# A change to a kernel

A Trainium2 kernel in Tile for eight cores. Each change is traced through the code before it is run; then its result is given, and at the end why.

## The inputs

From the reference program:

~~~python
D_MODEL = 1024
BATCH = 1
SEQ = 1024
DEPTH = 1
EPS = 1e-6
A_WIDTH = 768
A_GROUPS = 4
A_GROUP_DIM = A_WIDTH // A_GROUPS
CHUNK = 128
B_PATTERNS = ((128, 1), (512, 4), (2048, 16))
B_GROUPS = len(B_PATTERNS)
B_HEADS_PER_GROUP = 4
B_HEADS = B_GROUPS * B_HEADS_PER_GROUP
B_HEAD_DIM = 64
B_QKV_WIDTH = B_HEADS * B_HEAD_DIM
B_OUT_WIDTH = B_HEADS_PER_GROUP * B_HEAD_DIM
BLOCK = 128
MEM_LEN = 256
M_HEADS = 4
M_HEAD_DIM = 128
M_WIDTH = M_HEADS * M_HEAD_DIM
N_BRANCHES = 3
REL_BUCKETS = 32
REL_MAX_DISTANCE = 2048
IN_SIZES = (A_WIDTH, A_WIDTH, A_WIDTH,
            B_QKV_WIDTH, B_QKV_WIDTH, B_QKV_WIDTH, B_OUT_WIDTH,
            M_WIDTH, M_WIDTH,
            N_BRANCHES * D_MODEL)
IN_TOTAL = sum(IN_SIZES)
kernel_name = "hybrid_sgu_dilated_memory_block"
_first_inputs = setup_float32
_narrow_inputs = setup_float32
~~~

The reference program's inputs, by name, type and shape, before any split over the cores:

~~~text
x: bfloat16 [1, 1024, 1024]
mem: bfloat16 [1, 256, 1024]
norm_w: bfloat16 [1024]
w_in: bfloat16 [1024, 8960]
gate_b: bfloat16 [3, 1024]
a_v_norm_w: bfloat16 [768]
a_v_norm_b: bfloat16 [768]
a_spatial_w: bfloat16 [4, 128, 128]
a_spatial_b: bfloat16 [4, 128]
b_q_norm_w: bfloat16 [64]
b_k_norm_w: bfloat16 [64]
rel_bias: bfloat16 [32, 12]
mem_norm_w: bfloat16 [1024]
m_w_kv: bfloat16 [1024, 1024]
m_q_norm_w: bfloat16 [128]
m_k_norm_w: bfloat16 [128]
proj_a: bfloat16 [768, 1024]
proj_b: bfloat16 [256, 1024]
proj_m: bfloat16 [512, 1024]
w_out: bfloat16 [1024, 1024]
~~~

## The kernel

This version passes the check below.

~~~python
import math
import ml_dtypes
import numpy as np
import concourse.bass as bass
from concourse import mybir
from concourse.libnrt import (
    TRN2_NUM_CORES_PER_NODE,
    PhysicalAddress,
    get_dma_mask_from_physical,
    logical_to_physical_core_id,
)
from concourse.kernels.custom_comms.operand import DstId, remote_transfer
BF = mybir.dt.bfloat16
F32 = mybir.dt.float32
ACT = mybir.ActivationFunctionType
ALU = mybir.AluOpType
AX = mybir.AxisListType
GROUPS = [list(range(8))]
EPS = 1e-6
NEG = -1e30
LW = 384
def input_shard_spec():
    t = ("core_a", "core_b")
    return {
        "x": (None, t, None),
        "gate_b": (None, "hbm"),
        "a_v_norm_w": ("hbm",),
        "a_v_norm_b": ("hbm",),
        "a_spatial_w": ("hbm", None, None),
        "a_spatial_b": ("hbm", None),
        "m_w_kv": (None, ("core_a", "core_b", "hbm")),
        "proj_a": (None, "hbm"),
        "proj_b": (None, "hbm"),
        "proj_m": (None, "hbm"),
        "w_out": (None, "hbm"),
    }
def bucket_of(dist):
    d = np.asarray(dist)
    df = np.maximum(d, 1).astype(np.float32)
    large = 16 + (
        np.log(df / np.float32(16)).astype(np.float32) / np.float32(math.log(2048 / 16)) * np.float32(16)
    ).astype(np.int32)
    return np.where(d < 16, d, np.minimum(large, 31))
def bias_onehot():
    oh = np.zeros((33, 3, LW), np.float32)
    for i in range(LW):
        diff = 255 - i
        for kind in range(3):
            ok = diff >= 0 and (diff <= 128 if kind < 2 else diff % 4 == 0)
            if ok:
                oh[int(bucket_of(diff * (1 if kind == 0 else 4))), kind, i] = 1.0
            else:
                oh[32, kind, i] = NEG
    return oh.reshape(33, 3 * LW).astype(ml_dtypes.bfloat16)
def const_table():
    ident = np.eye(128, dtype=np.float32)
    bd = np.kron(np.eye(2), np.ones((64, 64))).astype(np.float32)
    perm = np.zeros((2, 2, 128, 128), np.float32)
    for n in range(2):
        for p in range(128):
            tok = 128 * n + p
            r, i = tok % 4, tok // 4
            perm[n, r // 2, p, (r % 2) * 64 + i] = 1.0
    e = np.zeros((128, 3, 128), np.float32)
    e[0, 0, :] = 1
    e[0, 1, :64] = 1
    e[32, 1, 64:] = 1
    e[32, 2, :] = 1
    causal = (np.arange(128)[:, None] <= np.arange(128)[None, :]).astype(np.float32)
    cols = [ident, bd, np.ones((128, 128), np.float32), causal]
    cols += [perm[n, t] for n in range(2) for t in range(2)]
    cols += [e.reshape(128, 384), ident[::-1]]
    return np.concatenate(cols, 1).astype(ml_dtypes.bfloat16)
def halo_mask():
    m = np.zeros((8, 128, 3), np.float32)
    m[0:4, :, 0] = math.sqrt(128.0)
    m[4:8, :, 1] = 1.0
    m[0:2, :, 2] = NEG
    return m
def assign(masks, n):
    taken, out = 0, [0] * len(masks)
    for i in sorted(range(len(masks)), key=lambda i: bin(masks[i]).count("1")):
        eng = [e for e in range(16) if (masks[i] & ~taken) >> e & 1][:n]
        assert len(eng) == n
        for e in eng:
            out[i] |= 1 << e
        taken |= out[i]
    return out
class Sender:
    def __init__(self, tc, cc):
        self.tc, self.cc = tc, cc
    def __call__(self, *sends):
        for arm in self.tc.SwitchCoreId([mybir.EngineType.Pool], n=4 * TRN2_NUM_CORES_PER_NODE):
            r = arm.logical % 8
            base = arm.logical - r
            for sem, plan, n_eng, *local in sends:
                if plan is None:
                    self.cc.wait_inc(sem, 32, acquire_for_writing=n_eng, block_collective=True)
                    continue
                todo = plan(r)
                if len(todo[0]) == 4:
                    sem = todo[0][3]
                    todo = [todo[0][:3]]
                phys = [logical_to_physical_core_id(base + d, arm.node_id_4, trn_type="TRN2") for d, _, _ in todo]
                engs = assign([get_dma_mask_from_physical(arm.pa.phys, p) for p in phys], n_eng)
                pas = [PhysicalAddress.from_phys(p) for p in phys]
                if len(todo) == 1:
                    self.cc.remote_dma(
                        todo[0][1], todo[0][2], remote_sem=sem, pid=pas[0].pnc, routing_id=pas[0].rid,
                        dma_engine_mask=engs[0], local_sem=local[0] if local else None,
                    )
                else:
                    self.cc.remote_dma_fused([
                        remote_transfer(
                            dst_ids=[DstId(rid=pa.rid, pnc=pa.pnc)], dma_engine_mask=m, remote_sem=sem.sem,
                            src=src, dst=dst,
                        )
                        for pa, m, (_, dst, src) in zip(pas, engs, todo)
                    ])
def kernel(tc, ins, outs):
    nc = tc.nc
    consts = nc.inline_tensor(const_table(), name="const_tab")
    oh_d = nc.inline_tensor(bias_onehot(), name="bias_oh")
    hm_d = nc.inline_tensor(halo_mask(), name="halo_tab")
    with (
        tc.sbuf_pool(name="sb", bufs=1) as sb,
        tc.sbuf_pool(name="wk", bufs=2) as wk,
        tc.psum_pool(name="pm", bufs=4) as pm,
        tc.psum_pool(name="pb", bufs=2) as pb,
        tc.tile_pool(name="dr", bufs=1, space=bass.MemoryType.DRAM) as dr,
    ):
        def T(shape, dt=BF, name=None, tag=None):
            return sb.tile(shape, dt, name=name, tag=tag or name)
        R = {
            "KV": T([128, 4, 256], name="rKV"),
            "ST": T([128, 4], F32, name="rST"),
            "A": T([128, 4, 6, 64], name="rA"),
            "H": T([128, 2, 128], name="rH"),
            "O": T([128, 2, 3, 160], name="rO"),
            "YA": T([128, 3, 256], name="rYA"),
            "YBM": T([128, 3, 256], name="rYBM"),
            "M": T([128, 2, 4, 128], name="rM"),
            "Out": T([128, 2, 2, 8, 256], name="rOut"),
        }
        with tc.collective(replica_groups=GROUPS, shared_outs=[t[:] for t in R.values()], sems=15) as cc:
            with tc.manual_schedule():
                body(tc, nc, ins, outs[0], consts, oh_d, hm_d, wk, pm, pb, dr, T, cc, R)
def body(tc, nc, ins, out, consts, oh_d, hm_d, wk, pm, pb, dr, T, cc, R):
    send = Sender(tc, cc)
    V, A, P, G, S = nc.vector, nc.scalar, nc.tensor, nc.gpsimd, nc.sync
    sems = iter(cc.sems)
    w_in = ins["w_in"]
    rKV, rST, rA, rH, rO, rYA, rYBM, rM, rOut = (
        R[k] for k in ("KV", "ST", "A", "H", "O", "YA", "YBM", "M", "Out"))
    def psum(shape, dt=F32):
        return pm.tile(shape, dt, name="mm")
    def mm(o, l, r, start, stop):
        P.matmul(o, lhsT=l, rhs=r, start=start, stop=stop)
    big = []
    def load(dst, src, depth=3):
        ld = S.dma_start(out=dst, in_=src)
        if len(big) >= depth:
            tc.add_manual_dep(
                ld.ins, big[-depth].ins.name,
                mybir.DependencyInfo(mybir.DependencyClass.Sync, mybir.DependencyReason.DATA), reason="in flight")
        big.append(ld)
    A.preload_act_table_set("natural_log_exp_and_others")
    warm = T([128, 256], name="warm")
    V.memset(warm[:], 0.0)
    x_sb = T([128, 2, 1024], name="x_sb", tag="tA")
    for n, eng in ((0, S), (1, A)):
        eng.dma_start(out=x_sb[:, n], in_=ins["x"][0, n * 128:(n + 1) * 128, :])
    ct = T([128, 1536], name="ct")
    A.dma_start(out=ct[:, 0:128], in_=consts[:, 0:128])
    prx = T([8, 128], name="prx")
    A.dma_start(out=prx[:], in_=ins["norm_w"].rearrange("(k p) -> k p", p=128))
    pid = nc.partition_id()
    c = pid & 1
    wq12 = T([128, 8, 3, 256], name="wq12", tag="tD")
    def load12(kind):
        load(wq12[:, :, kind, :],
             w_in[:, bass.ds(2560 + kind * 768 + c * 256, 256)].rearrange("(k p) n -> p k n", p=128))
    wq0 = T([128, 8, 3, 128], name="wq0", tag="tE")
    def load0(kind):
        load(wq0[:, :, kind, :],
             w_in[:, bass.ds(2304 + kind * 768 + c * 128, 128)].rearrange("(k p) n -> p k n", p=128))
    load12(0)
    load12(1)
    S.dma_start(out=ct[:, 128:384], in_=consts[:, 128:384])
    load12(2)
    prm = T([4, 128], name="prm")
    for i, nm in ((0, "b_q_norm_w"), (1, "b_k_norm_w")):
        src = ins[nm][:]
        S.dma_start(out=prm[i:i + 1, :],
                    in_=bass.AP(tensor=src.tensor, offset=src.offset, ap=[[0, 1], [0, 2], [1, 64]]))
    load0(0)
    S.dma_start(out=prm[2:3, :], in_=ins["m_q_norm_w"].rearrange("(k p) -> k p", p=128))
    S.dma_start(out=prm[3:4, :], in_=ins["m_k_norm_w"].rearrange("(k p) -> k p", p=128))
    load0(1)
    rb = T([33, 6], name="rb")
    V.memset(rb[32:33], 1.0)
    S.dma_start(out=rb[0:32, 0:2], in_=ins["rel_bias"][:, bass.ds(c * 2, 2)])
    S.dma_start(out=rb[0:32, 2:6], in_=ins["rel_bias"][:, bass.ds(4 + c * 4, 4)])
    load0(2)
    oh = T([33, 2, LW], name="oh")
    S.dma_start(out=oh[:, 0], in_=oh_d[:, 0:LW])
    S.dma_start(out=oh[:, 1], in_=oh_d[:, bass.ds((c + 1) * LW, LW)])
    def wload(name, col, n, pieces=1, hook=None):
        t = T([128, 8, n], name=name)
        kk = 8 // pieces
        for i in range(pieces):
            load(t[:, i * kk:(i + 1) * kk],
                 w_in[i * kk * 128:(i + 1) * kk * 128, bass.ds(col, n)].rearrange("(k p) n -> p k n", p=128))
            if hook and i == 0:
                hook()
        return t
    w_mq = wload("w_mq", 4864 + c * 256, 256)
    cs = T([128, 3], F32, name="cs")
    S.dma_start(out=cs[:], in_=hm_d[bass.ds(pid, 1)].rearrange("a p k -> p (a k)"))
    isk, hm = cs[:, 0:2], cs[:, 2:3]
    mem_sb = T([128, 2, 1024], name="mem_sb", tag="tB")
    load(mem_sb[:], ins["mem"][0].rearrange("(n p) d -> p n d", p=128))
    memw = T([128, 8], name="memw")
    S.dma_start(out=memw[:], in_=ins["mem_norm_w"].rearrange("(p j) -> p j", j=8))
    wkv = T([128, 8, 128], name="wkv")
    load(wkv[:], ins["m_w_kv"].rearrange("(p j) n -> p j n", j=8))
    ld = dr.tile([6, LW], BF, name="ld")
    bt = T([128, 6, 256], name="bt")
    lb0 = T([2, LW], name="lb0")
    lb1 = T([4, LW], name="lb1")
    mh = T([128, 2], F32, name="mh")
    V.memset(mh[:], -0.5)
    epb = T([128, 3], F32, name="epb")
    V.memset(epb[:, 0:1], 64 * EPS)
    V.memset(epb[:, 1:2], 128 * EPS)
    V.memset(epb[:, 2:3], EPS)
    ident = ct[:, 0:128]
    bdiag = ct[:, 128:256]
    ones = ct[:, 256:384]
    causal = ct[:, 384:512]
    perm = [[ct[:, 512 + (n * 2 + t) * 128:640 + (n * 2 + t) * 128] for t in range(2)] for n in range(2)]
    flip = ct[:, 1408:1536]
    erow = [ct[:, 1024 + f * 128:1152 + f * 128] for f in range(3)]
    qp0 = T([128, 2, 256], name="qp0")
    qp12 = T([128, 2, 2, 256], name="qp12")
    vv = T([128, 2, 512], name="vv")
    va = T([128, 7, 2, 66], name="va")
    def keep_warm(n):
        wps = pb.tile([128, 256], F32, name="sp")
        for i in range(n):
            mm(wps[:], warm[:, 0:128], warm[:], True, True)
    keep_warm(11)
    def squares(src, n, ss):
        junk = wk.tile([128, 1024], BF, name="junk")
        V.scalar_tensor_tensor(junk[:, 0:512], src[:, n, 0:512], 1.0 / 1024, src[:, n, 0:512], op0=ALU.mult,
                               op1=ALU.mult, accum_out=ss[:, n, 0:1])
        A.activation(junk[:, 512:1024], src[:, n, 512:1024], ACT.Square, scale=1.0 / 32, accum_out=ss[:, n, 1:2])
        V.tensor_scalar(ss[:, n, 0:1], ss[:, n, 0:1], EPS, None, op0=ALU.add)
    def row_rstd(n, ss):
        A.activation(ss[:, n, 0:1], ss[:, n, 1:2], ACT.Ln, bias=ss[:, n, 0:1])
        A.activation(ss[:, n, 0:1], ss[:, n, 0:1], ACT.Exp, scale=-0.5)
    def row_diag(n, ss, dg):
        V.tensor_scalar(dg[:, n], ident, ss[:, n, 0:1], None, op0=ALU.mult)
    hT = T([128, 8, 256], name="hT")
    xss = T([128, 2, 2], F32, name="xss")
    dgx = T([128, 2, 128], name="dgx")
    pt = T([128, 8], F32, name="pt")
    def x_T(n):
        for kk in range(2):
            tp = pm.tile([128, 4, 128], F32, name="mm")
            for k4 in range(4):
                k = kk * 4 + k4
                mm(tp[:, k4], x_sb[:, n, k * 128:(k + 1) * 128], dgx[:, n], True, True)
            cut = 4 if kk == 0 else 0 if n == 0 else 2
            for k4 in range(cut, 4):
                k = kk * 4 + k4
                A.activation(hT[:, k, n * 128:(n + 1) * 128], tp[:, k4], ACT.Copy, scale=pt[:, k:k + 1])
            if cut:
                V.tensor_tensor(
                    hT[:, kk * 4:kk * 4 + cut, n * 128:(n + 1) * 128], tp[:, 0:cut],
                    pt[:, kk * 4:kk * 4 + cut].unsqueeze(2).to_broadcast([128, cut, 128]), op=ALU.mult)
    pp = pb.tile([128, 8], BF, name="tp")
    P.transpose(pp[:], prx[:], ident[0:8, 0:8])
    squares(x_sb, 0, xss)
    row_rstd(0, xss)
    squares(x_sb, 1, xss)
    row_diag(0, xss, dgx)
    row_rstd(1, xss)
    V.tensor_copy(pt[:], pp[:])
    x_T(0)
    row_diag(1, xss, dgx)
    x_T(1)
    keep_warm(6)
    for t in (qp0, qp12, vv):
        G.memset(t[:], 0.0)
    G.memset(va[:], 1.0)
    pn = T([128, 4], F32, name="pn")
    wkm = T([128, 1], F32, name="wkm")
    def head_params():
        pp = pb.tile([128, 4], BF, name="tp")
        P.transpose(pp[:], prm[:], ident[0:4, 0:4])
        V.tensor_copy(pn[:], pp[:])
        V.tensor_scalar(pn[:, 1:2], pn[:, 1:2], 8.0, None, op0=ALU.mult)
    def projT_steps(ps, w, col):
        for k in range(8):
            mm(ps, w[:, k, col * 128:(col + 1) * 128], hT[:, k], k == 0, k == 7)
            if k == 3:
                yield
    def projT(ps, w, col):
        for _ in projT_steps(ps, w, col):
            pass
    def rnorm(src, mat, eb, width):
        sq = wk.tile([128, 512], BF, name="sq")
        A.activation(sq[:, 0:width], src, ACT.Square)
        def rest():
            ssp = pb.tile([128, width], F32, name="sp")
            mm(ssp[:], mat, sq[:, 0:width], True, True)
            rr = wk.tile([128, 512], F32, name="rr")
            A.activation(rr[:, 0:width], ssp[:], ACT.Ln, bias=epb[:, eb:eb + 1])
            A.activation(rr[:, 0:width], rr[:, 0:width], ACT.Exp, scale=-0.5)
            return rr[:, 0:width]
        return rest
    sA = T([128, 4, 6, 64], name="sA")
    def to_sA(kind, ps, wcol, rr):
        for hp in range(2):
            V.scalar_tensor_tensor(
                sA[:, :, kind * 2 + hp, :], ps[:, hp].rearrange("p (i r) -> p r i", r=4), wcol,
                rr[:, hp * 256:(hp + 1) * 256].rearrange("p (i r) -> p r i", r=4), op0=ALU.mult, op1=ALU.mult)
    pq = []
    rest = []
    for kind in range(3):
        ps = psum([128, 2, 256])
        for hp in range(2):
            for k in range(8):
                mm(ps[:, hp], wq12[:, k, kind, hp * 128:(hp + 1) * 128], hT[:, k], k == 0, k == 7)
        pq.append(ps)
        if kind == 1:
            head_params()
        if kind > 0:
            to_sA(kind - 1, pq[kind - 1], pn[:, 0:1] if kind == 1 else pn[:, 1:2], rest[kind - 1]())
        if kind < 2:
            rest.append(rnorm(ps[:].rearrange("p a b -> p (a b)"), bdiag, 0, 512))
    A.activation(sA[:, :, 4, :], pq[2][:, 0].rearrange("p (i r) -> p r i", r=4), ACT.Copy)
    V.tensor_copy(sA[:, :, 5, :], pq[2][:, 1].rearrange("p (i r) -> p r i", r=4))
    s = next(sems)
    send((s, lambda r: [(2 * t + r % 2, rA[:, r // 2], sA[:, t]) for t in range(4)], 4))
    cc.wait_inc(s, 16, acquire=[rA[:]])
    lp0 = pb.tile([2, LW], F32, name="tp")
    mm(lp0[:], rb[:, 0:2], oh[:, 0], True, True)
    V.tensor_copy(lb0[:], lp0[:])
    lp1 = pb.tile([4, LW], F32, name="tp")
    mm(lp1[:], rb[:, 2:6], oh[:, 1], True, True)
    A.activation(lb1[:], lp1[:], ACT.Copy)
    def lb_store():
        S.dma_start(out=ld[0:2], in_=lb0[:])
        S.dma_start(out=ld[2:6], in_=lb1[:])
    w_av = wload("w_av", 768 + c * 384, 384, 2)
    w_au = wload("w_au", 0 + c * 384, 384, 2, lb_store)
    S.dma_start(out=ct[:, 384:1536], in_=consts[:, 384:1536])
    base = ld[0, :]
    S.dma_start(out=bt[:], in_=bass.AP(tensor=base.tensor, offset=base.offset, ap=[[1, 128], [LW, 6], [1, 256]]))
    prg = T([12, 128], name="prg")
    S.dma_start(out=prg[:], in_=ins["gate_b"].rearrange("b (m p) -> (b m) p", p=128))
    sw = T([128, 2, 128], name="sw")
    S.dma_start(out=sw[:], in_=ins["a_spatial_w"].rearrange("g t s -> t g s"))
    bs = T([128, 128], name="bs")
    G.memset(bs[:], 0.0)
    S.dma_start(out=bs[0:1, :], in_=ins["a_spatial_b"][0:1, :])
    S.dma_start(out=bs[32:33, :], in_=ins["a_spatial_b"][1:2, :])
    lnw = T([128, 384], name="lnw")
    lnb = T([128, 384], name="lnb")
    S.dma_start(out=lnw[:], in_=ins["a_v_norm_w"][:].partition_broadcast(128))
    S.dma_start(out=lnb[:], in_=ins["a_v_norm_b"][:].partition_broadcast(128))
    w_az = wload("w_az", 1536 + c * 384, 384, 2)
    w_bz = wload("w_bz", 4608 + c * 128, 128)
    w_mz = wload("w_mz", 5376 + c * 256, 256)
    w_g = [wload("w_g%d" % b, 5888 + b * 1024 + c * 512, 512, 2) for b in range(3)]
    def pload(t, src, kt):
        rows = kt // 2 * 128
        for half in range(2):
            off = (c if half == 0 else 1 - c) * rows
            load(t[:, half], src[bass.ds(off, rows), :].rearrange("(k p) n -> p k n", p=128))
        return t
    late = T([128, 8, 512], name="late_w", tag="tD")
    late2 = T([128, 3, 2, 512], name="late2_w", tag="tE")
    pa_w = pload(T([128, 2, 3, 512], name="pa_w"), ins["proj_a"], 6)
    pm_w = pload(late2[:, 0:2].rearrange("p a k n -> p a k n"), ins["proj_m"], 4)
    pb_w = pload(late2[:, 2:3].rearrange("p a (b k) n -> p (a b) k n", k=1), ins["proj_b"], 2)
    wo_w = pload(late[:].rearrange("p (a k) n -> p a k n", a=2), ins["w_out"], 8)
    xres = T([128, 2, 512], name="xres", tag="tA")
    load(xres[:], ins["x"][0, :, bass.ds(c * 512, 512)].rearrange("(n p) d -> p n d", p=128))
    mss = T([128, 2, 2], F32, name="mss")
    dgm = T([128, 2, 128], name="dgm")
    for n in range(2):
        squares(mem_sb, n, mss)
    k0 = T([128, 2, 2, 128], name="k0")
    ps = psum([128, 2, 256])
    for kind in range(2):
        for k in range(8):
            mm(ps[:, kind], wq0[:, k, kind, :], hT[:, k], k == 0, k == 7)
    rest0 = rnorm(ps[:].rearrange("p a b -> p (a b)"), bdiag, 0, 512)
    pv = psum([128, 256])
    for k in range(8):
        mm(pv[:], wq0[:, k, 2, :], hT[:, k], k == 0, k == 7)
    for n in range(2):
        row_rstd(n, mss)
        row_diag(n, mss, dgm)
    V.tensor_scalar(wkm[:], pn[:, 3:4], isk[:, 0:1], None, op0=ALU.mult)
    G.tensor_tensor(wkv[:], wkv[:], memw[:].unsqueeze(2).to_broadcast([128, 8, 128]), op=ALU.mult)
    psm = psum([128, 512])
    for h in range(2):
        projT(psm[:, h * 256:(h + 1) * 256], w_mq, h)
    restm = rnorm(psm[:], ones, 1, 512)
    memT = T([128, 8, 256], name="memT")
    def mem_T(n):
        mv_ = mem_sb[:, n].rearrange("p (q j) -> p j q", j=8)
        for kk in range(2):
            tp = pb.tile([128, 4, 128], F32, name="tp")
            for k4 in range(4):
                mm(tp[:, k4], mv_[:, kk * 4 + k4], dgm[:, n], True, True)
            dst = memT[:, kk * 4:kk * 4 + 4, n * 128:(n + 1) * 128]
            if kk:
                A.activation(dst, tp[:], ACT.Copy)
            else:
                V.tensor_copy(dst, tp[:])
    mem_T(0)
    mqT = T([128, 2, 256], name="mqT")
    V.scalar_tensor_tensor(mqT[:].rearrange("p a b -> p (a b)"), psm[:], pn[:, 2:3], restm(), op0=ALU.mult, op1=ALU.mult)
    mem_T(1)
    rr = rest0().rearrange("p (a b) -> p a b", a=2)
    A.activation(k0[:, :, 1, :], pv[:].rearrange("p (n t) -> p n t", n=2), ACT.Copy)
    V.scalar_tensor_tensor(
        k0[:, :, 0, :], ps[:, 1].rearrange("p (n t) -> p n t", n=2), pn[:, 1:2],
        rr[:, 1].rearrange("p (n t) -> p n t", n=2), op0=ALU.mult, op1=ALU.mult)
    for h in range(2):
        sl = slice(h * 64, h * 64 + 64)
        V.scalar_tensor_tensor(qp0[sl, h], ps[sl, 0], pn[sl, 0:1], rr[sl, 0], op0=ALU.mult, op1=ALU.mult)
    s = next(sems)
    send((s, lambda r: [((r + 2) % 8, rH[:], k0[:, 1])], 8))
    cc.wait_inc(s, 8, acquire=[rH[:]])
    gv = T([128, 2, 384], F32, name="gv")
    st = T([128, 4], F32, name="st")
    def proj_av(n):
        ps = psum([128, 384])
        for k in range(8):
            mm(ps[:], hT[:, k, n * 128:(n + 1) * 128], w_av[:, k], k == 0, k == 7)
        return ps
    for g in range(2):
        for h in range(2):
            sl = slice(h * 64, h * 64 + 64)
            V.tensor_copy(qp12[sl, g, h].rearrange("p (t i) -> p t i", t=4), rA[sl, :, g, :])
    vp = T([128, 2, 256], name="vp")
    for g in range(2):
        V.tensor_copy(vp[:, g].rearrange("p (t i) -> p t i", t=4), rA[:, :, 4 + g, :])
    bh = T([128, 2, 256], name="bh")
    def v_tiles(srcs, slot0):
        n = len(srcs)
        tp = pb.tile([128, n, 128], BF, name="tp")
        for i, s in enumerate(srcs):
            P.transpose(tp[:, i], s, ident)
        V.tensor_copy(va[:, slot0:slot0 + n, :, 0:64], tp[:].rearrange("p n (h d) -> p n h d", h=2))
    swT = T([128, 2, 128], name="swT")
    mv = T([128, 2, 2, 128], name="mv")
    gb = T([128, 12], F32, name="gb")
    def prep_b():
        v_tiles([vp[:, g, n * 128:(n + 1) * 128] for g in range(2) for n in range(2)], 3)
    def prep_0():
        V.tensor_scalar(bh[:, :, 0:128], bt[:, 0:2, 0:128], hm, None, op0=ALU.add)
        V.tensor_copy(bh[:, :, 128:256], bt[:, 0:2, 128:256])
        v_tiles([rH[:, 1], k0[:, 0, 1], k0[:, 1, 1]], 0)
    def prep_a():
        tp = pb.tile([128, 2, 128], BF, name="tp")
        for g in range(2):
            P.transpose(tp[:, g], sw[:, g], ident)
        V.tensor_tensor(swT[:], tp[:], causal.unsqueeze(1).to_broadcast([128, 2, 128]), op=ALU.mult)
        tp = pb.tile([128, 12], BF, name="tp")
        P.transpose(tp[:], prg[:], ident[0:12, 0:12])
        V.tensor_scalar(gb[:], tp[:], 0.5, None, op0=ALU.mult)
    def prep_m():
        tp = pb.tile([128, 2, 2, 128], BF, name="tp")
        for kt in range(2):
            for h in range(2):
                P.transpose(tp[:, kt, h], rKV[:, 2 + h, kt * 128:(kt + 1) * 128], ident)
        V.tensor_copy(mv[:], tp[:])
    pav = [proj_av(0)]
    kvp = psum([128, 256])
    for k in range(8):
        mm(kvp[:], wkv[:, k], memT[:, k], k == 0, k == 7)
    restk = rnorm(kvp[:], ones, 1, 256)
    pav.append(proj_av(1))
    sKV = T([128, 256], name="sKV")
    rr = restk()
    V.tensor_scalar(rr, rr, wkm[:], isk[:, 1:2], op0=ALU.mult, op1=ALU.add)
    V.tensor_tensor(sKV[:], kvp[:], rr, op=ALU.mult)
    s = next(sems)
    send((s, lambda r: [(2 * t + (r % 4) // 2, rKV[:, (r // 4) * 2 + r % 2], sKV[:]) for t in range(4)], 4))
    cc.wait_inc(s, 16, acquire=[rKV[:]])
    for n in range(2):
        A.activation(gv[:, n], pav[n][:], ACT.Gelu, accum_out=st[:, n:n + 1])
    uT = T([128, 3, 256], name="uT")
    ps = psum([128, 2, 256])
    projT(ps[:, 0], w_au, 0)
    prep_b()
    projT(ps[:, 1], w_au, 1)
    A.activation(uT[:, 0:2], ps[:], ACT.Gelu)
    prep_a()
    for n in range(2):
        junk = wk.tile([128, 1024], BF, name="junk")
        V.scalar_tensor_tensor(junk[:, 0:384], gv[:, n], 1.0, gv[:, n], op0=ALU.mult, op1=ALU.mult, accum_out=st[:, 2 + n:3 + n])
    s = next(sems)
    send((s, lambda r: [(r ^ 1, rST[:], st[:])], 16))
    cc.wait_inc(s, 16, acquire=[rST[:]])
    ps = psum([128, 256])
    projT(ps[:], w_au, 2)
    A.activation(uT[:, 2], ps[:], ACT.Gelu)
    A.preload_act_table_set("exp_and_others")
    def layer_norm():
        mom = T([128, 4], F32, name="mom")
        V.tensor_tensor(mom[:], st[:], rST[:], op=ALU.add)
        V.tensor_scalar(mom[:], mom[:], 1.0 / 768, None, op0=ALU.mult)
        var = T([128, 2], F32, name="var")
        V.scalar_tensor_tensor(var[:], mom[:, 0:2], -1.0, mom[:, 0:2], op0=ALU.mult, op1=ALU.mult)
        V.tensor_tensor(var[:], var[:], mom[:, 2:4], op=ALU.add)
        V.tensor_scalar(var[:], var[:], 0.0, EPS, op0=ALU.max, op1=ALU.add)
        G.tensor_tensor(var[:], var[:], mh[:], op=ALU.pow)
        yield
        for n in range(2):
            vn = wk.tile([128, 384], F32, name="vn")
            V.tensor_scalar(vn[:], gv[:, n], mom[:, n:n + 1], var[:, n:n + 1], op0=ALU.subtract, op1=ALU.mult)
            G.tensor_tensor(vn[:], vn[:], lnw[:], op=ALU.mult)
            for g in range(2):
                G.tensor_tensor(
                    vv[:, n, g * 320:g * 320 + 192], vn[:, g * 192:(g + 1) * 192], lnb[:, g * 192:(g + 1) * 192],
                    op=ALU.add)
            yield
    def unit(qs, ks, bias, vslots, dst):
        nk = len(ks)
        w = 128 * nk
        sp = pb.tile([128, 2, w], F32, name="sp")
        for h in range(2):
            for i, kx in enumerate(ks):
                mm(sp[:, h, i * 128:(i + 1) * 128], qs[h], kx, i == 0, False)
            mm(sp[:, h], flip, bias[h], False, True)
        V.reduce_max(dst[:, :, 65], sp[:], axis=AX.X, negate=True)
        nm = wk.tile([128, 2], F32, name="nm")
        V.tensor_copy(nm[:], dst[:, :, 65])
        pe = wk.tile([128, 2, w], BF, name="pe")
        for h in range(2):
            A.activation(pe[:, h], sp[:, h], ACT.Exp, bias=nm[:, h:h + 1])
        yield
        yield
        tp = pb.tile([128, 2, nk, 128], BF, name="tp")
        for h in range(2):
            for i in range(nk):
                P.transpose(tp[:, h, i], pe[:, h, i * 128:(i + 1) * 128], ident)
        pT = wk.tile([128, 2, nk, 128], BF, name="pT")
        V.tensor_copy(pT[:], tp[:])
        yield
        op = pb.tile([128, 2, 65], F32, name="sp")
        for h in range(2):
            for i in range(nk):
                mm(op[:, h], pT[:, h, i], va[:, vslots[i], h, 0:65], i == 0, i == nk - 1)
        V.tensor_copy(dst[:, :, 0:65], op[:])
        yield
    oS = T([128, 2, 2, 2, 66], name="oS")
    o0 = T([128, 2, 2, 66], name="o0")
    pTm = T([128, 2, 2, 2, 128], name="pTm")
    def unit12(g, n):
        return unit([qp12[:, g, h, n * 128:(n + 1) * 128] for h in range(2)],
                    [rA[:, 2 * i:2 * i + 2, 2 + g, :] for i in range(n + 1)],
                    [bt[:, 2 + 2 * g + h, 0 if n else 128:256] for h in range(2)],
                    [3 + g * 2 + i for i in range(n + 1)], oS[:, n, g])
    def unit0(n):
        return unit([qp0[:, h, n * 128:(n + 1) * 128] for h in range(2)],
                    [rH[:, 0] if n == 0 else k0[:, 0, 0], k0[:, n, 0]],
                    [(bh if n == 0 else bt)[:, h] for h in range(2)], [n, n + 1], o0[:, n])
    def unitM(n):
        sp = pb.tile([128, 2, 256], F32, name="sp")
        for h in range(2):
            mm(sp[:, h], mqT[:, h, n * 128:(n + 1) * 128], rKV[:, h], True, True)
        nm = wk.tile([128, 2], F32, name="nm")
        V.reduce_max(nm[:], sp[:], axis=AX.X, negate=True)
        pe = wk.tile([128, 2, 256], BF, name="pe")
        ll = wk.tile([128, 2], F32, name="ll")
        for h in range(2):
            A.activation(pe[:, h], sp[:, h], ACT.Exp, bias=nm[:, h:h + 1], accum_out=ll[:, h:h + 1])
        yield
        V.reciprocal(ll[:], ll[:])
        for h in range(2):
            V.tensor_scalar(pe[:, h], pe[:, h], ll[:, h:h + 1], None, op0=ALU.mult)
        yield
        tp = pb.tile([128, 2, 2, 128], BF, name="tp")
        for h in range(2):
            for i in range(2):
                P.transpose(tp[:, h, i], pe[:, h, i * 128:(i + 1) * 128], ident)
        V.tensor_copy(pTm[:, :, :, n, :], tp[:])
        yield
        yield
    Z = {}
    pending = []
    thg = T([128, 3, 4, 256], name="thg")
    uz = T([128, 3, 256], name="uz")
    yA = T([128, 3, 256], name="yA")
    yBM = T([128, 3, 256], name="yBM")
    yB, yM, rYB, rYM = yBM[:, 0:1], yBM[:, 1:3], rYBM[:, 0:1], rYBM[:, 1:3]
    def zpair(name, jobs):
        ps = psum([128, 2, 256])
        for j, (w, col) in enumerate(jobs):
            yield from projT_steps(ps[:, j], w, col)
            if j == 0:
                yield
        th = wk.tile([128, 2, 256], BF, name="th")
        A.activation(th[:], ps[:], ACT.Tanh, scale=0.5)
        Z[name] = T([128, 2, 256], name=name)
        def finish():
            V.scalar_tensor_tensor(Z[name][:], th[:], 1.0, ps[:], op0=ALU.add, op1=ALU.mult)
            if name == "z01":
                G.tensor_tensor(uz[:, 0:2], uT[:, 0:2], Z[name][:], op=ALU.mult)
            if name == "z2b":
                G.tensor_tensor(uz[:, 2], uT[:, 2], Z[name][:, 0], op=ALU.mult)
        pending.append(finish)
        yield
    def gate(b, n):
        ps = psum([128, 4, 128])
        for m in range(4):
            for k in range(8):
                mm(ps[:, m], w_g[b][:, k, m * 128:(m + 1) * 128], hT[:, k, n * 128:(n + 1) * 128], k == 0, k == 7)
            if m < 3:
                yield
        for m in range(4):
            A.activation(thg[:, b, m, n * 128:(n + 1) * 128], ps[:, m], ACT.Tanh, scale=0.5,
                         bias=gb[:, b * 4 + m:b * 4 + m + 1])
        yield
    mg = [T([128, 4, 128], name="mg%d" % n) for n in range(2)]
    mT = T([128, 2, 4, 128], name="mT")
    def gated(n, b, own, peer, w, kt, dst, m0=0, m1=4):
        ps = psum([128, m1 - m0, 128])
        for m in range(m0, m1):
            for half, y in ((0, own), (1, peer)):
                for k in range(kt):
                    mm(ps[:, m - m0], w[:, half, k, m * 128:(m + 1) * 128], y[:, k, n * 128:(n + 1) * 128],
                       half == 0 and k == 0, half == 1 and k == kt - 1)
            if m in (0, 2):
                yield
        V.scalar_tensor_tensor(dst[:, m0:m1], thg[:, b, m0:m1, n * 128:(n + 1) * 128], 1.0,
                               ps[:], op0=ALU.add, op1=ALU.mult)
        yield
    blocks = [[(0, 0)], [(1, 0), (2, 1)], [(3, 1)]]
    def y_a():
        for f in range(3):
            ps = psum([128, 2, 128])
            for n in range(2):
                for j, (b, g) in enumerate(blocks[f]):
                    mm(ps[:, n], vv[:, n, b * 128:(b + 1) * 128], swT[:, g], j == 0, False)
                mm(ps[:, n], erow[f], bs[:], False, True)
            V.scalar_tensor_tensor(
                yA[:, f], ps[:].rearrange("p n t -> p (n t)"), 0.5, uz[:, f], op0=ALU.mult, op1=ALU.mult)
        s = next(sems)
        send((s, lambda r: [(r ^ 1, rYA[:], yA[:])], 16))
        cc.wait_inc(s, 16, acquire=[rYA[:]])
        yield
    def y_m():
        ps = psum([128, 2, 256])
        for h in range(2):
            for i in range(2):
                mm(ps[:, h], mv[:, i, h], pTm[:, h, i].rearrange("p n t -> p (n t)"), i == 0, i == 1)
        V.scalar_tensor_tensor(yM, ps[:], 0.5, Z["zm"][:], op0=ALU.mult, op1=ALU.mult)
        s = next(sems)
        send((s, lambda r: [(r ^ 1, rYBM[:], yBM[:])], 16))
        cc.wait_inc(s, 16, acquire=[rYBM[:]])
    def fill():
        yield from zpair("z01", [(w_az, 0), (w_az, 1)])
        yield from zpair("z2b", [(w_az, 2), (w_bz, 0)])
        yield from zpair("zm", [(w_mz, 0), (w_mz, 1)])
        yield from gate(0, 0)
        yield from gate(1, 0)
        yield from y_a()
        yield from gate(2, 0)
        yield from gated(0, 0, yA, rYA, pa_w, 3, mg[0])
        yield from gate(0, 1)
        yield from gate(1, 1)
        yield from gate(2, 1)
        yield from gated(1, 0, yA, rYA, pa_w, 3, mg[1])
    def combine():
        o4 = rO[:, :, :, 0:132].rearrange("p t g (h d) -> p t g h d", h=2)
        nmv = T([128, 2, 2], F32, name="nmv")
        V.tensor_reduce(nmv[:], o4[:, :, :, :, 65].rearrange("p t g h -> p t h g"), axis=AX.X, op=ALU.min)
        eg = T([128, 2, 3, 2], F32, name="eg")
        V.tensor_tensor(eg[:], nmv[:].unsqueeze(2).to_broadcast([128, 2, 3, 2]), o4[:, :, :, :, 65], op=ALU.subtract)
        A.activation(eg[:], eg[:], ACT.Exp)
        yield
        lt = T([128, 2, 3, 2], F32, name="lt")
        V.tensor_tensor(lt[:], eg[:], o4[:, :, :, :, 64], op=ALU.mult)
        V.tensor_reduce(nmv[:], lt[:].rearrange("p t g h -> p t h g"), axis=AX.X, op=ALU.add)
        V.reciprocal(nmv[:], nmv[:])
        V.tensor_tensor(eg[:], eg[:], nmv[:].unsqueeze(2).to_broadcast([128, 2, 3, 2]), op=ALU.mult)
        yc = T([128, 2, 3, 2, 64], name="yc")
        V.tensor_tensor(
            yc[:].rearrange("p t g h d -> p (t g) h d"), o4.rearrange("p t g h d -> p (t g) h d")[:, :, :, 0:64],
            eg[:].rearrange("p t g h -> p (t g) h").unsqueeze(3).to_broadcast([128, 6, 2, 64]), op=ALU.mult)
        for g in (1, 2):
            V.tensor_tensor(yc[:, :, 0], yc[:, :, 0], yc[:, :, g], op=ALU.add)
        yield
        tp = pb.tile([128, 2, 128], BF, name="tp")
        for t in range(2):
            P.transpose(tp[:, t], yc[:, t, 0].rearrange("p h d -> p (h d)"), ident)
        V.scalar_tensor_tensor(
            yB[:, 0].rearrange("p (i r) -> p r i", r=4), tp[:].rearrange("p t (r i) -> p (t r) i", r=2), 0.5,
            Z["z2b"][:, 1].rearrange("p (i r) -> p r i", r=4), op0=ALU.mult, op1=ALU.mult)
        yield
    comb = combine()
    filler = fill()
    F = lambda: next(filler, None)
    units = [unit12(0, 0), unit12(0, 1), unit12(1, 0), unit12(1, 1), unit0(0), unit0(1), unitM(0), unitM(1)]
    ln = layer_norm()
    for j in range(len(units) + 2):
        if j >= 2:
            next(units[j - 2])
        while pending:
            pending.pop(0)()
        if j == 5:
            s = next(sems)
            oSf = oS[:].rearrange("p n g h d -> p n g (h d)")
            send((s, lambda r: [
                (2 * t + hp, rO[(r // 2 % 2) * 64:(r // 2 % 2) * 64 + 64, r // 4, 1 + r % 2, 0:132],
                 oSf[(t % 2) * 64:(t % 2) * 64 + 64, t // 2, hp]) for t in range(4) for hp in range(2)], 2))
            cc.wait_inc(s, 16, acquire=[rO[:, :, 1:3]])
        if j < len(units):
            next(units[j])
        F()
        F()
        if 1 <= j <= len(units):
            next(units[j - 1])
        if j < len(units):
            next(units[j])
        if j in (3, 4, 5):
            next(ln, None)
        if j == 2:
            prep_0()
        if j == 3:
            prep_m()
        if j == 7:
            op = pb.tile([128, 2, 132], F32, name="sp")
            for t in range(2):
                for n in range(2):
                    mm(op[:, t], perm[n][t], o0[:, n].rearrange("p h d -> p (h d)"), n == 0, n == 1)
            V.tensor_copy(rO[:, :, 0, 0:132], op[:])
            next(comb)
        if j == 8:
            next(comb)
        F()
    def merge_b(n):
        tb = wk.tile([128, 4, 128], BF, name="tb")
        for _ in gated(n, 1, yB, rYB, pb_w, 1, tb):
            pass
        V.tensor_tensor(mg[n][:], mg[n][:], tb[:], op=ALU.add)
    def merge_m(n):
        tm = wk.tile([128, 4, 128], BF, name="tm")
        for m0 in (0, 2):
            for _ in gated(n, 2, yM, rYM, pm_w, 2, tm, m0, m0 + 2):
                pass
            V.tensor_tensor(mT[:, n, m0:m0 + 2], tm[:, m0:m0 + 2], mg[n][:, m0:m0 + 2], op=ALU.add)
        s = next(sems)
        return s, (s, lambda r: [(r ^ 1, rM[:, n], mT[:, n])], 16)
    F()
    F()
    next(comb)
    y_m()
    for _ in range(4):
        F()
    merge_b(0)
    s, out0 = merge_m(0)
    send(out0)
    cc.wait_inc(s, 16, acquire=[rM[:, 0]])
    for _ in filler:
        pass
    merge_b(1)
    oo = [[T([128, 256], name="oo%d%d" % (n, q)) for q in range(2)] for n in range(2)]
    s7 = {}
    own = next(sems)
    done = next(sems)
    pso = {}
    def wo(n, half, q):
        y = (mT, rM)[half]
        if half == 0:
            pso[n, q] = psum([128, 256])
        ps = pso[n, q]
        for k in range(4):
            mm(ps[:], y[:, n, k], wo_w[:, half, k, q * 256:(q + 1) * 256],
               half == 0 and k == 0, half == 1 and k == 3)
        if half == 1:
            V.scalar_tensor_tensor(oo[n][q][:], ps[:], 0.5, xres[:, n, q * 256:(q + 1) * 256],
                                   op0=ALU.mult, op1=ALU.add)
    def out_send(n, q):
        s7[n, q] = next(sems)
        return (s7[n, q], lambda r: [
            (0, rOut[:, n, q, r], oo[n][q][:]) if r else (0, rOut[:, n, q, 0, 0:8], oo[n][q][:, 0:8], own)], 8, done)
    wo(0, 0, 0)
    wo(0, 1, 0)
    sm1, merged1 = merge_m(1)
    wo(0, 0, 1)
    wo(0, 1, 1)
    send(out_send(0, 0), merged1, out_send(0, 1))
    cc.wait_inc(sm1, 16, acquire=[rM[:, 1]])
    wo(1, 0, 0)
    wo(1, 0, 1)
    wo(1, 1, 0)
    wo(1, 1, 1)
    send(out_send(1, 0), out_send(1, 1), (done, None, [oo[n][q][:] for n in range(2) for q in range(2)]))
    dst = out[0].rearrange("(t n p) (c q d) -> n c q p t d", n=2, p=128, c=2, q=2)
    with tc.If(pid == 0):
        for n in range(2):
            for q in range(2):
                A.dma_start(out=dst[n, 0, q, :, 0], in_=oo[n][q][:])
        for n in range(2):
            for q in range(2):
                cc.wait_inc(s7[n, q], 56, acquire=[rOut[:, n, q, 1:8]])
                ro = rOut[:, n, q].rearrange("p (t c) d -> p c t d", c=2)
                S.dma_start(out=dst[n, 1, q], in_=ro[:, 1])
                S.dma_start(out=dst[n, 0, q, :, 1:4], in_=ro[:, 0, 1:4])
        cc.wait_inc(own, 32, acquire=[rOut[:, :, :, 0]])
~~~

## The check

Each version is built for the chip and then run in the instruction-level simulator with its race detector on. The run must end, and the outputs must be finite and agree with the reference within bounds. A version can fail by a data race, a semaphore race, a deadlock, NaN or inf, wrong values, a read of memory that it has not written, or a refusal by the build. The simulator fills memory that was never written with NaN and refuses most reads of bytes that still belong to an earlier tile. Tile gives a tile its slot at its first write; tiles of one tag take their slots in the order in which the code first writes them, while other ready work may be reordered; a deadlock over slots is found when the kernel is built.

## Change 1, to the kernel above

~~~diff
--- before.py
+++ after.py
@@ -249,7 +249,7 @@
         wps = pb.tile([128, 256], F32, name="sp")
         for i in range(n):
             mm(wps[:], warm[:, 0:128], warm[:], True, True)
-    keep_warm(11)
+    keep_warm(14)
     def squares(src, n, ss):
         junk = wk.tile([128, 1024], BF, name="junk")
         V.scalar_tensor_tensor(junk[:, 0:512], src[:, n, 0:512], 1.0 / 1024, src[:, n, 0:512], op0=ALU.mult,
@@ -265,20 +265,23 @@
     xss = T([128, 2, 2], F32, name="xss")
     dgx = T([128, 2, 128], name="dgx")
     pt = T([128, 8], F32, name="pt")
-    def x_T(n):
-        for kk in range(2):
-            tp = pm.tile([128, 4, 128], F32, name="mm")
-            for k4 in range(4):
-                k = kk * 4 + k4
-                mm(tp[:, k4], x_sb[:, n, k * 128:(k + 1) * 128], dgx[:, n], True, True)
-            cut = 4 if kk == 0 else 0 if n == 0 else 2
-            for k4 in range(cut, 4):
-                k = kk * 4 + k4
-                A.activation(hT[:, k, n * 128:(n + 1) * 128], tp[:, k4], ACT.Copy, scale=pt[:, k:k + 1])
-            if cut:
-                V.tensor_tensor(
-                    hT[:, kk * 4:kk * 4 + cut, n * 128:(n + 1) * 128], tp[:, 0:cut],
-                    pt[:, kk * 4:kk * 4 + cut].unsqueeze(2).to_broadcast([128, cut, 128]), op=ALU.mult)
+    def x_T(n, pieces):
+        todo = []
+        for k0, k1, on_act, pool, nm in pieces:
+            tp = pool.tile([128, k1 - k0, 128], F32, name=nm)
+            for k in range(k0, k1):
+                mm(tp[:, k - k0], x_sb[:, n, k * 128:(k + 1) * 128], dgx[:, n], True, True)
+            todo.append((k0, k1, on_act, tp))
+        def evac():
+            cols = slice(n * 128, (n + 1) * 128)
+            for k0, k1, on_act, tp in todo:
+                if on_act:
+                    for k in range(k0, k1):
+                        A.activation(hT[:, k, cols], tp[:, k - k0], ACT.Copy, scale=pt[:, k:k + 1])
+                else:
+                    V.tensor_tensor(hT[:, k0:k1, cols], tp[:],
+                                    pt[:, k0:k1].unsqueeze(2).to_broadcast([128, k1 - k0, 128]), op=ALU.mult)
+        return evac
     pp = pb.tile([128, 8], BF, name="tp")
     P.transpose(pp[:], prx[:], ident[0:8, 0:8])
     squares(x_sb, 0, xss)
@@ -287,13 +290,13 @@
     row_diag(0, xss, dgx)
     row_rstd(1, xss)
     V.tensor_copy(pt[:], pp[:])
-    x_T(0)
+    evac0 = x_T(0, [(0, 4, False, pm, "mm"), (4, 8, True, pm, "mm")])
+    keep_warm(4)
     row_diag(1, xss, dgx)
-    x_T(1)
-    keep_warm(6)
-    for t in (qp0, qp12, vv):
-        G.memset(t[:], 0.0)
-    G.memset(va[:], 1.0)
+    evac0()
+    evac1 = x_T(1, [(0, 4, False, pm, "mm"), (4, 6, True, pm, "mm"), (6, 8, False, pb, "sp")])
+    evac1()
+    keep_warm(4)
     pn = T([128, 4], F32, name="pn")
     wkm = T([128, 1], F32, name="wkm")
     def head_params():
~~~

### Trace

1. The diff, hunk by hunk.
 - Hunk 1: `keep_warm(11)` becomes `keep_warm(14)`. It touches one `pb` tile of tag "sp" and reads `warm`.
 - Hunk 2: `x_T(n)` becomes `x_T(n, pieces)`. It issues the matmuls into PSUM tiles and returns a closure `evac` that writes `hT`. The names `k0`, `k1`, `nm`, `pool` and `todo` are new.
 - Hunk 3, first part: `x_T(0)` is split into matmuls, `keep_warm(4)`, `row_diag(1, ...)`, then `evac0()`. `x_T(1)` uses two "mm" tiles and one "sp" tile. `keep_warm(6)` becomes `keep_warm(4)`.
 - Hunk 3, second part: the lines `for t in (qp0, qp12, vv): G.memset(t[:], 0.0)` and `G.memset(va[:], 1.0)` are deleted. No added line in any hunk contains a memset.

2. Hunk 1. The loop writes the same `wps[:]`, 256 fp32 = 1 KiB, with `True, True` each time. `warm` is written by `V.memset(warm[:], 0.0)`. Three more trips change only time. Closed.

3. Do the new PSUM tiles fit? `pm` has tag "mm" with 4 slots; `pb` has "sp" and "tp" with 2 each, 8 banks in all.
 - `x_T(0)` takes mm slots 0 and 1, each [128, 4, 128] F32 = 2 KiB.
 - `x_T(1)` takes (0,4) = 2 KiB and (4,6) = 1 KiB in mm slots 2 and 3, and (6,8) = 1 KiB in "sp".
 - No tile exceeds a bank and the tags are old, so the pools do not grow. Closed.

4. Can the slots deadlock? The "sp" first writes go: warm-up of 14, warm-up of 4, the (6,8) piece, warm-up of 4.
 - The third needs the first slot back. Its only accessors are PE matmuls issued earlier, so it is released.
 - The fourth needs the second warm-up tile, again PE only.
 - The first `psum(...)` of the projections needs mm slot 0, whose readers are in `evac0()`. That call is traced before `x_T(1)` and depends only on matmuls and `pt`.
 - No cycle forms. Closed.

5. Is `hT` written in full?
 - n = 0: piece (0,4) on Vector writes k 0..3, piece (4,8) on Scalar writes k 4..7, columns 0:128.
 - n = 1: (0,4) Vector, (4,6) Scalar, (6,8) Vector, columns 128:256.
 - PSUM indices are `k - k0`, so 0..3, 0..1 and 0..1, all within the tiles.
 - `pt[:, k0:k1].unsqueeze(2).to_broadcast([128, k1 - k0, 128])` matches `tp[:]` in shape. The Vector instruction has one PSUM tensor input, and the PSUM page of the Trainium skill allows at most one. `pt` is in SBUF. Legal.

6. Does the closure capture the wrong values? `todo` is a fresh list for each call and holds `tp` explicitly; `n` is a parameter. `evac` unpacks its own `k0, k1, on_act, tp`. The outer `k0 = T(...)` lies in `body`, and assignment inside `x_T` and `evac` makes local names, so the later K/V tile is not disturbed. Closed.

7. Is `dgx` ready? `row_diag(0, ...)` precedes `x_T(0)`, and `row_diag(1, ...)` precedes `x_T(1)`. `row_diag(1)` now stands before `evac0()` on Vector; it writes `dgx[:, 1]` and the matmuls of `x_T(0)` read `dgx[:, 0]`. `V.tensor_copy(pt[:], pp[:])` is traced before both evacuations. Closed.

8. The deleted memsets: who now writes `qp12`? The only other writer is `V.tensor_copy(qp12[sl, g, h]...)` with `sl = slice(h * 64, h * 64 + 64)`.
 - g = 0, h = 0 writes partitions 0..63 of `qp12[:, 0, 0]`; g = 0, h = 1 writes 64..127 of `qp12[:, 0, 1]`.
 - g = 1 does the same.
 - So half of every [128, 256] plane is not written: partitions 64..127 for h = 0 and 0..63 for h = 1.

9. Is the unwritten half read? `unit12(0, 0)` passes `qp12[:, g, h, n * 128:(n + 1) * 128]`, all 128 partitions, as `lhsT` in `mm(sp[:, h, ...], qs[h], kx, ...)`. For h = 0 the contraction covers partitions 64..127, which nothing wrote.
 - The zeros were what masked the other head's keys in `rA`, so the read is essential.
 - `qp12` is a `bufs=1` tile with its own name as tag, so no slot of an earlier tile supplies a defined value. The bytes were never written, and the simulator holds NaN there.
 - This read happens at j = 0, on the first unit, on every schedule.

10. Are the other three buffers hit too?
 - `qp0[sl, h]` is written only on `sl`; `unit0` reads `qp0[:, h, ...]`. Same fault.
 - `va`: `v_tiles` writes `va[:, slot0:slot0 + n, :, 0:64]`. The output matmul reads `va[:, vslots[i], h, 0:65]`, so column 64, the ones column that gives the softmax denominator, was never written.
 - `vv`: `layer_norm` writes `g * 320:g * 320 + 192`, so 0:192 and 320:512. `y_a` reads blocks `b = 1` (128:256) and `b = 2` (256:384), covering the unwritten 192:320.

11. Could a write elsewhere supply them? All uses of the four names are in the printed kernel: `T(...)`, the deleted memsets, the partial writes above, and the reads. No DMA or collective targets them. The faults stand.

12. Could something fail before step 9? Up to the units, every collective buffer is filled as before: `sA`, `k0`, `sKV` and `st` do not use the four tiles. The build sees legal operands in the new lines. No semaphore or send changes, and removing Pool memsets removes no wait that another consumer of different data relied on.

13. Weighing. The reordered transpose and evacuation code is sound. The certain fault is the loss of the initial fills; the first to be met is the `qp12` read in `unit12(0, 0)`, then `va` column 64, then `qp0` and `vv`. The bytes are unwritten memory that would also turn into NaN in the scores, so NaN is the near alternative name for the same failure. The forecast is a read of memory that was never written.

Verdict before the run: it reads memory that it has not written, or goes out of bounds (chance of passing: 2 in 100).

### Result

The version read memory that it had not written, or went out of bounds.

~~~text
concourse.bass_interp.WorkerFailure: Worker process crashed during simulation: 3 (exit code 1), 5 (exit code 1)
Worker 3 raised RuntimeError: Attempt to read data for sbuf tensor qp12_181 (id: 35) accessed memory that's partially uninitialized
(The other workers' errors are in this exception's `raised`, and on stderr.)
~~~

## Trying a fix

Steps 8 and 9 already found this fault: qp12_181 in the message of worker 3 is the tile `qp12`, whose other-head partitions stay unwritten once its memset is deleted. Step 10 names the same slip in `qp0`, `va` and `vv`, so all four fills must return, before their partial writes.

~~~diff
--- before.py
+++ after.py
@@ -298,4 +298,7 @@
     evac1()
     keep_warm(4)
+    for t in (qp0, qp12, vv):
+        G.memset(t[:], 0.0)
+    G.memset(va[:], 1.0)
     pn = T([128, 4], F32, name="pn")
     wkm = T([128, 1], F32, name="wkm")
~~~

The four fills return at their old place, ahead of every partial write, so the other head's half of `qp12` and `qp0` is zero, `va` column 64 is one and the gap in `vv` is zero. They take no new tile, semaphore or PSUM bank. What remains is a second fault hidden in the new `x_T`: slot order in tag "sp" or a piece of `hT`. Steps 3 to 7 hold on both, so that risk is small. Chance of passing: 95 in 100.

The patched version passed the check.

The run confirms that the patched version passes in the simulator (it was not run on a chip), and that the new `x_T` and the warm-up counts pass together with the fills. The patch cures the fault. It gives up only the removal of the fills from after `x_T(1)`; by the code, directly after the `T(...)` lines of the four tiles would also do.

## Why change 1 failed

The rule that decides is in the description of the check: a version can fail by a read of memory that it has not written. Before the change, the fills traced ahead of the partial writes protected the reads: zeros cancelled the other head's keys in the contraction, and 1.0 in `va` column 64 made the softmax denominator. A chip would be harmed too (not run): the code shows leftover SBUF bytes entering the scores, the denominator and the spatial matmul.

The trace in hindsight. Steps 8 and 9 decided it, naming the tensor that the message reports. Recounted: `qp12` lacks 64 of 128 partitions per plane; `va` lacks column 64 of the 0:65 that is read; `vv` lacks 192:320 of the 128:384 that `y_a` reads through blocks 1 and 2. The first run settles `qp12` alone; the message shown names none of the faults of step 10 in `qp0`, `va` and `vv`, and the error of worker 5 is not printed. The patched version fills all four tiles and passes, which agrees with step 10 but does not test each of those faults by itself.

To carry over. When a change moves or drops fills, compare for each filled tile the slices its remaining writers cover with the slices its readers take; a block-diagonal operand such as `qp12` and a ones column such as that of `va` depend on the fill.
